# A change to a kernel

A Trainium2 kernel in raw Bass. Each change is traced through the code before it is run; then its result is given, and at the end why.

## The inputs

From the reference program:

~~~python
D_MODEL = 1024
BATCH = 1
SEQ = 256
DEPTH = 2
CHUNK = 64
Q_BLOCK = 128
N_A_LAYERS = DEPTH // 2
N_B_LAYERS = DEPTH - N_A_LAYERS
DIFF_HEADS = 8
DIFF_HEAD_DIM = D_MODEL // (2 * DIFF_HEADS)
DIFF_V_DIM = 2 * DIFF_HEAD_DIM
SB_HEADS = 16
SB_HEAD_DIM = D_MODEL // SB_HEADS
PEER_HEADS = 8
PEER_N_KEYS = 128
PEER_N_EXPERTS = PEER_N_KEYS * PEER_N_KEYS
PEER_TOPK = 16
PEER_QUERY_DIM = 128
PEER_HALF = PEER_QUERY_DIM // 2
PEER_TOKEN_BLOCK = 128
ROPE_THETA = 10000.0
LN_EPS = 1e-5
RMS_EPS = 1e-5
DEEPNORM_ALPHA = (2.0 * DEPTH) ** 0.25
DEEPNORM_BETA = (8.0 * DEPTH) ** -0.25
DEPTH_2 = 4
N_MIXERS = 3
D_FF = 4 * D_MODEL
RMS_EPS_2 = 1e-6
N_BUCKETS = 32
MAX_DISTANCE = 128
N_BIAS_HEADS = 16
A_HEADS = 16
A_HEAD_DIM = 64
IDX_HEADS = 8
IDX_DIM = 64
TOPK_MAX = 256
A_IN = A_HEADS * A_HEAD_DIM + 2 * A_HEAD_DIM + IDX_HEADS * IDX_DIM + IDX_DIM + IDX_HEADS
B_HEADS = 16
B_KV_HEADS = 4
B_HEAD_DIM = 64
WINDOW = 128
B_IN = (B_HEADS + 2 * B_KV_HEADS) * B_HEAD_DIM
def setup_inputs(seed=0):
    out = dict(first_inputs(seed))
    for name, value in second_inputs(seed + 1).items():
        if name != "x":
            out[name + "_2"] = value
    return out
def setup_inputs(seed=0):
    import zlib
    import numpy as np
    out = dict(_drawn_inputs(seed))
    spreads = {}
    factors = {'a_q_gain_2': 8.0,
     'a_k_gain_2': 8.0,
     'b_q_gain_2': 8.0,
     'b_k_gain_2': 8.0,
     'c_q_a_gain_2': 8.0,
     'c_kv_a_gain_2': 8.0,
     'c_q_gain_2': 8.0,
     'c_k_gain_2': 8.0}
    for name, (base, spread) in spreads.items():
        noise = np.random.default_rng([zlib.crc32(name.encode()), seed]).standard_normal(out[name].shape)
        drawn = base * np.exp(spread * noise) if base else spread * noise
        out[name] = __import__('jax').numpy.asarray(drawn.astype(out[name].dtype))
    for name, factor in factors.items():
        out[name] = (out[name] * factor).astype(out[name].dtype)
    return out
~~~

## The kernel

This version passes the check below. Parts that the changes do not touch are left out, as marked.

~~~python
import itertools
import math
from contextlib import ExitStack
import numpy as np
import concourse.bass as bass
from concourse import mybir
F32 = mybir.dt.float32
F32R = mybir.dt.float32r
U32 = mybir.dt.uint32
I32 = mybir.dt.int32
ALU = mybir.AluOpType
ACT = mybir.ActivationFunctionType
AX = mybir.AxisListType
P = 128
T = 256
NT = T // P
D = 1024
KB = D // P
BANK = 512
SLOTS = 4
SLOT_COLS = 512
FF = 4 * D
FB = FF // P
HD = 64
HEADS = 16
DIFF_V = 128
PEER_HEADS, PEER_KEYS, TOPK, SEL = 8, 128, 16, 128
# ... lines 28 to 60 left out
DIAGONALS = 4
# ... lines 62 to 69 left out
STICK_TURN, PIECE_COLS = 8, 256
# ... lines 71 to 102 left out
        at, width = CONST_COLS[name]
# ... lines 104 to 137 left out
        before = self.total
# ... lines 139 to 142 left out
        self.bank, self.filled, self.freed, self.free = bank, filled, freed, freed - 1
# ... lines 144 to 151 left out
def build(nc, A, out):
    es = ExitStack()
    with es:
# ... lines 155 to 207 left out
        sums = sb("sums", [P, 64])
# ... lines 209 to 216 left out
        keysT = heads_arena[:, KB * T + D:KB * T + 2 * D].rearrange("p (h k) -> p h k", h=PEER_HEADS)
        scores = y[:, :, 0:2048]
        peer_qT = heads_arena[:, 0:D].rearrange("p (b t) -> p b t", t=P)
# ... lines 220 to 249 left out
        psum = [es.enter_context(nc.psum_tensor(f"psum{b}", [P, BANK], F32)) for b in range(8)]
# ... lines 251 to 271 left out
        psum_filled = [sem(f"psum_filled{b}") for b in range(8)]
        psum_freed = [sem(f"psum_freed{b}") for b in range(8)]
# ... lines 274 to 338 left out
        def group(bank, times=1, fill=True):
            g = Group(bank, fills[bank] + 1, frees[bank] + 1)
            fills[bank] += times if fill else 0
            frees[bank] += times
            return g
# ... lines 344 to 472 left out
        class Stick:
            def __init__(self, t):
# ... lines 475 to 480 left out
                queries = column_pieces(A["w_q_b"][0], 0)
                self.k, self.q, self.v, self.pieces = [], [], [], []
                for n in range(4):
                    for kind, src in ((self.k, keys), (self.q, queries), (self.v, values)):
                        kind.append(Piece(src[n], len(self.pieces), banks[0]))
                        self.pieces.append(kind[-1])
                self.s = [group(4 + b % 2) for b in range(self.n)]
                self.later = [group((6, banks[1])[b % 2]) for b in range(self.n)]
                self.out = [group(7, fill=False) for _ in range(2)]
# ... lines 490 to 492 left out
                self.peer_q = [Piece(src, first + 4 + n, banks[n % 2]) for n, src in enumerate(column_pieces(A["peer_w_q"][1], 0))]
                self.scores = [group(4 + b) for b in range(4)]
            def heads(self, b):
                return range(4 * b, 4 * b + 4) if self.t == 0 else range(2 * b, 2 * b + 2)
        class Index:
            def __init__(self, t):
                self.t, self.used0 = t, relu_used.plan(IDX_HEADS)
                self.s = [group(4 + (u + 2) % 4) for u in range(IDX_HEADS)]
        class Mlp:
            def __init__(self, up, down):
# ... lines 503 to 517 left out
                self.up = [[group(4 + n % 2 * 2 + b, fill=False) for b in range(2)] for n in range(half)]
                self.down = [[group(2 * t + c, fill=False) for c in range(2)] for t in range(NT)]
# ... lines 520 to 527 left out
        def plan_mixed(w):
            return [group(2 * (w % NT) + half, fill=False) for half in range(2)]
# ... lines 530 to 538 left out
        def diff_block(t, n, bank):
            return (diff_chunks[n], 0, n * SLOT_COLS, SLOT_COLS, t, group(bank))
# ... lines 541 to 543 left out
        bias_row_group = group(5)
# ... lines 545 to 548 left out
        later_blocks = {2: diff_block(1, 2, 0)}
        diff_out_turn = maps_turned(0, (4, 5))
        diff_out_chunks = [halved_chunk(A["w_o_a"][0], 0, high_heads, high_heads_loaded, 16, None),
                           in_weights(A["w_o_a"][0], 1, 2, later_blocks[2][-1])]
        diff_out_blocks = [(c, 0, n * SLOT_COLS, SLOT_COLS, 0, group(1 + n)) for n, c in enumerate(diff_out_chunks)]
        later_blocks[3] = diff_block(1, 3, 3)
        peer_turn = Turn(turn_tile(x, xT, 0), (4, 5))
# ... lines 556 to 568 stand in the diff
            ln_root[run], ln_done[run] = root_asked.plan(), x_ready.plan() + 1
            if run == (0, 0):
                diff_root.append(root_asked.plan())
            if run == (3, 0):
                early_root = root_asked.plan()
        mixed = [plan_mixed(0)]
        second = Second()
        mixed.append(plan_mixed(1))
        stick = [Stick(0)]
        mixed.append(plan_mixed(2))
# ... lines 579 to 585 stand in the diff
            slot_release[slot] = (value_mixed.sem, picks[-1] + 1)
        early_normed = y[:, :, 2 * D:3 * D]
        early_in = TileProjection(chunks_laid_out(A["a_w_in"][0], A_IN), (0, 2, 3, 1), (0, 1, 2, 3))
        early_turn = Turn(turn_tile(early_normed, xT, 0), (4, 5))
        early_block = early_in.plan(0, 0)
        bias_groups = [group(4 + n % 4) for n in range(8)]
        class Layer:
# ... lines 593 to 635 left out
            def plan_window(self):
# ... lines 637 to 651 left out
                self.sink0 = sink_asked.plan(NT * HEADS // (BANK // HD))
                sink_given.plan(NT * HEADS // (BANK // HD))
# ... lines 654 to 727 left out
        def _(sp):
# ... lines 729 to 756 left out
            def load_keys(layer):
                sp.dma_start(keysT, A["peer_sub_keys"][layer]).then_inc(keys_loaded, 16)
# ... lines 759 to 790 left out
            load_chunks(peer_chunks)
            load_stick(second.o)
            load_stick(second.peer_q[0:2])
            load_ln(1)
            load_stick(second.peer_q[2:])
            scored = second.scores[3]
            sp.wait_ge(psum_filled[scored.bank], scored.filled)
            load_keys(1)
            for s in stick:
# ... lines 800 to 803 left out
                load_stick(s.peer_q[0:2])
                load_ln(3 if s.t == 0 else 5)
                load_stick(s.peer_q[2:])
            scored = stick[1].scores[3]
# ... lines 808 to 822 left out
            for t in range(NT):
                for half, g in enumerate(layers[-1].mlp.down[t]):
                    columns = slice(half * BANK, (half + 1) * BANK)
# ... lines 826 to 829 left out
        def _(pe):
            def bank_free(g):
                if g.free > 0:
                    pe.wait_ge(psum_freed[g.bank], g.free)
            def copied(g):
                pe.wait_ge(psum_freed[g.bank], g.freed)
            def turns(turn, first=0, last=None):
                for srcs, dst, g in turn.groups[first:last]:
                    bank_free(g)
                    rows = dst.shape[0]
                    for j, src in enumerate(srcs):
                        n = src.shape[0]
                        mm = pe.transpose(psum[g.bank][0:rows, j * P:j * P + n], src, identity[0:n, 0:n])
                    mm.then_inc(psum_filled[g.bank], 1)
            def project(blocks, block0=0, turned=None, source=xT, in_parts=False, second_half=None):
                slot_chunk = None
                for n, (c, c0, _, w, t, g) in enumerate(blocks):
# ... lines 847 to 849 left out
                    bank_free(g)
                    for k in range(c.rows):
                        if second_half and k == KB // 4:
                            second_half()
                        if n == 0 and turned and k % 4 == 0:
                            copied(turned[k // 4])
                        if in_parts and k % (KB // FIRST_PARTS) == 0:
                            pe.wait_ge(first_loaded[k * FIRST_PARTS // KB], 32)
# ... lines 858 to 867 stand in the diff
                mm.then_inc(psum_filled[g.bank], 1)
            def turn_normed(turn, n):
                pe.wait_ge(normed.sem, n + 1)
                turns(turn)
# ... lines 872 to 875 left out
            def map_scores(g, t, h, nk):
                rows = slice(HD * (h % 2), HD * (h % 2) + HD)
                pe.matmul(psum[g.bank][:, 0:nk], diff_q[t][rows, h // 2, :], diff_k[rows, h // 2, 0:nk], start=True, stop=True)\
                    .then_inc(psum_filled[g.bank], 1)
            def attend(att, kind, first=0, last=NT * HEADS, turn=None):
                q, k, v = heads_of(kind)
                for i in range(first, last + 4):
                    if i < last:
                        h, t, nk = unit(i)
                        g = att.s[i]
                        if kind == "latent":
# ... lines 887 to 889 left out
                            bank_free(g)
                            pe.matmul(psum[g.bank][:, 0:nk], q(h, t), k(h, nk), start=True, stop=True)\
                                .then_inc(psum_filled[g.bank], 1)
                        elif kind == "diff":
                            bank_free(g)
                            map_scores(g, t, h, nk)
                        elif i % 2 == 0:
                            bank_free(g)
                            pe.matmul(psum[g.bank][:, 0:2 * nk], qT[:, h // 2, t * P:(t + 1) * P], paired_keys(kind, h, nk),
                                      start=True, stop=True).then_inc(psum_filled[g.bank], 1)
                    if kind == "diff" and i == 2:
                        keep_clock(att.v[1], CLOCK_BRIDGE_START)
                    if first <= i - 2 < last:
# ... lines 903 to 906 left out
                        bank_free(g)
                        for b in range(t + 1):
                            mm = pe.transpose(psum[g.bank][:, b * P:(b + 1) * P], probs[:, u % 3, b * P:(b + 1) * P], identity)
                        mm.then_inc(psum_filled[g.bank], 1)
                    if first <= i - 4 < last:
# ... lines 912 to 915 left out
                        if u % att.per == 0:
                            bank_free(g)
                        at = u % att.per * att.dv
                        for b in range(t + 1):
                            mm = pe.matmul(psum[g.bank][:, at:at + att.dv], probsT[:, u % 3, b * P:(b + 1) * P], v(h, b),
                                           start=(b == 0), stop=(b == t))
                        mm.then_inc(unit_done.sem, 1)
            def piece_loaded_to(c):
                pe.wait_ge(piece_loaded[c.half], c.loaded)
                bank_free(c.group)
                return psum[c.group.bank]
            def turned_piece(c, t):
                to = piece_loaded_to(c)
                for j in range(2):
                    for k in range(KB):
                        mm = pe.matmul(to[:, j * P:(j + 1) * P], c.view[:, k, j * P:(j + 1) * P], xT[:, k, t * P:(t + 1) * P],
                                       start=(k == 0), stop=(k == KB - 1))
                mm.then_inc(psum_filled[c.group.bank], 1)
            def piece(c, t):
                to = piece_loaded_to(c)
                for k in range(KB):
                    mm = pe.matmul(to[:, 0:PIECE_COLS], xT[:, k, t * P:(t + 1) * P], c.view[:, k, :], start=(k == 0), stop=(k == KB - 1))
                mm.then_inc(psum_filled[c.group.bank], 1)
            def stick_scores(s, b):
# ... lines 940 to 943 left out
                for j in range(2):
# ... lines 945 to 947 left out
                    mm = pe.matmul(psum[g.bank][:, j * T:(j + 1) * T], stick_kT[:, pair, keys * P:(keys + 1) * P], stick_q[s.t][:, pair, :, :],
                                   start=(s.t > 0 and j == 0), stop=(s.t > 0 or j == 1))
                mm.then_inc(psum_filled[g.bank], 1)
            def stick_later(s, b):
# ... lines 952 to 955 left out
                if s.t == 0:
                    mm = pe.matmul(psum[g.bank][:, :], later, w, start=True, stop=True)
                else:
                    pe.matmul(psum[g.bank][:, T:2 * T], later, w[:, T:2 * T], start=True, stop=True)
                    pe.matmul(psum[g.bank][:, 0:T], later, w[:, 0:T], start=True, stop=False)
                    mm = pe.matmul(psum[g.bank][:, 0:T], ones, w[:, T:2 * T], start=False, stop=True)
                mm.then_inc(psum_filled[g.bank], 1)
            def stick_values(s, b):
# ... lines 964 to 968 left out
                for n, h in enumerate(heads):
                    to = psum[g.bank][HD * (h % 2):HD * (h % 2) + HD, h // 2 % 4 * P:(h // 2 % 4 + 1) * P]
                    for keys in range(s.t + 1):
                        mm = pe.matmul(to, y[:, keys, 2 * D + h * HD:2 * D + (h + 1) * HD], e[:, n if s.t == 0 else 2 * keys + n, :],
                                       start=(keys == 0), stop=(keys == s.t))
                mm.then_inc(unit_done.sem, 1)
            def stick_step(s, pair):
# ... lines 976 to 989 left out
                for j, first in enumerate(STICK_AT[t]):
# ... lines 991 to 999 left out
                    if pair == first + 6:
                        copied(s.v[(2 * j + 1 if t == 0 else j)].group)
                        for b in both:
                            stick_values(s, b)
            def late_step(s, pair):
# ... lines 1005 to 1013 left out
                if QUERY_PIECES <= pair < QUERY_PIECES + 4:
                    if pair == QUERY_PIECES:
                        copied(s.peer_turn.last)
                    turned_piece(s.peer_q[pair - QUERY_PIECES], t)
                if pair == QUERY_SCORES:
                    pe.wait_ge(keys_loaded, s.keys)
                    for c in s.peer_q:
                        copied(c.group)
                    scores_of(s.scores)
            def second_step(s, pair):
                c, _, _, w, t, g = s.block
                if pair < KB // 2:
                    if pair == 0:
                        bank_free(g)
                    for k in (2 * pair, 2 * pair + 1):
                        mm = pe.matmul(psum[g.bank][:, 0:w], xT[:, k, t * P:(t + 1) * P], c.columns(k, 0, w),
                                       start=(k == 0), stop=(k == KB - 1))
                    if pair == KB // 2 - 1:
                        mm.then_inc(psum_filled[g.bank], 1)
# ... lines 1033 to 1035 left out
                for j, first in enumerate(SECOND_AT):
                    turned = s.turned[j]
                    if pair == first:
# ... lines 1039 to 1041 left out
                        for m, g in enumerate(s.s[j]):
                            bank_free(g)
                            map_scores(g, t, 2 * j + m, T)
                    if pair == first + 2:
                        pe.wait_ge(probs_ready.sem, s.probs0 + 2 * j + 2)
                        bank_free(turned)
                        for m in range(2):
                            for b in range(NT):
                                mm = pe.transpose(psum[turned.bank][:, (2 * m + b) * P:(2 * m + b + 1) * P],
                                                  second_probs[2 * (j % 2) + m][:, b * P:(b + 1) * P], identity)
                        mm.then_inc(psum_filled[turned.bank], 1)
                    if pair == first + 4:
                        copied(turned)
                        g = s.values[j // 2]
                        if j % 2 == 0:
                            bank_free(g)
                        for m in range(2):
                            at = (j % 2 * 2 + m) * DIFF_V
                            for b in range(NT):
                                mm = pe.matmul(psum[g.bank][:, at:at + DIFF_V], second_probsT[j % 2][:, 2 * m + b, :],
                                               y[:, b, 2 * D + j * DIFF_V:2 * D + (j + 1) * DIFF_V], start=(b == 0), stop=(b == NT - 1))
                        mm.then_inc(unit_done.sem, 1)
                if pair == SECOND_O_TURN:
                    pe.wait_ge(in_ready.sem, diff_in0 + 4)
                    turns(s.o_turn)
            def first_queries():
# ... lines 1068 to 1085 stand in the diff
                    mm.then_inc(psum_filled[g.bank], 1)
            def mix(w, pair):
                if pair == 0:
                    for g in mixed[w]:
                        bank_free(g)
                for k in (2 * pair, 2 * pair + 1):
# ... lines 1092 to 1094 left out
                    for half, g in enumerate(mixed[w]):
                        mm = pe.matmul(psum[g.bank][:, :], diagonal[:, n % DIAGONALS, :], row[:, D + half * BANK:D + (half + 1) * BANK],
                                       start=(k == 0), stop=(k == SEL - 1))
                    mm.then_inc(value_mixed.sem, 1)
            def early_input(l, pair):
                if pair == EARLY_TURN:
                    turn_normed(l.x_turn[0], l.normed0)
                if EARLY_CHUNK <= pair < EARLY_CHUNK + KB // 2:
                    c, c0, _, w, t, g = l.in0[0][0]
                    if pair == EARLY_CHUNK:
                        pe.wait_ge(weight_loaded[c.slot], c.loaded)
                        bank_free(g)
                        for d in l.x_turn[0].done:
                            copied(d)
                    for k in (2 * (pair - EARLY_CHUNK), 2 * (pair - EARLY_CHUNK) + 1):
                        mm = pe.matmul(psum[g.bank][:, 0:w], xT[:, k, t * P:(t + 1) * P], c.view[:, k, c0:c0 + w],
                                       start=(k == 0), stop=(k == KB - 1))
                    if pair == EARLY_CHUNK + KB // 2 - 1:
                        mm.then_inc(psum_filled[g.bank], 1)
            def experts():
                for w in range(WINDOWS):
                    for pair in range(PAIRS_IN_TILE):
# ... lines 1117 to 1122 left out
                        if w < WINDOWS - 1:
                            late_step(late[w], pair)
                        mix(w, pair)
            def keep_clock(g, n):
                bank_free(g)
                for _ in range(n):
                    pe.matmul(psum[g.bank][:, :], identity, const[:, 0:BANK], start=True, stop=True)
            def index_scores(index):
                t = index.t
                for h, g in enumerate(index.s):
                    half = slice(HD * (h % 2), HD * (h % 2) + HD)
                    bank_free(g)
                    pe.matmul(psum[g.bank][:, 0:(t + 1) * P], qT[half, KB + h // 2, t * P:(t + 1) * P],
                              kT[half, 1, 0:(t + 1) * P], start=True, stop=True).then_inc(psum_filled[g.bank], 1)
            PARTS = ((0, 0), (0, 1), (1, 0))
            def mlp(l):
# ... lines 1139 to 1141 left out
                def up(n, q, i=0):
                    piece_ready(q, i)
                    w = [m.piece("up", part) for part in split_piece[q % SPLIT_SLOTS]]
                    for b, g in enumerate(m.up[n]):
                        pe.wait_ge(psum_freed[g.bank], i + g.free)
                        for k in range(KB):
# ... lines 1148 to 1151 left out
                            mm = pe.matmul(psum[g.bank][:, 0:T], w[1][:, k, b * P:(b + 1) * P], split_x[0][:, k, :],
                                           start=False, stop=(k == KB - 1))
                    mm.then_inc(piece_used.sem, 1)
# ... lines 1155 to 1163 left out
                def up_second(n, q):
                    w = [m.piece("up", part) for part in split_piece[q % SPLIT_SLOTS]]
                    for b, g in enumerate(m.up[n]):
                        for k in range(KB):
# ... lines 1168 to 1170 left out
                            mm = pe.matmul(psum[g.bank][:, 0:T], w[1][:, k, b * P:(b + 1) * P], split_x[0][:, k, :],
                                           start=False, stop=(k == KB - 1))
                    mm.then_inc(piece_used.sem, 1)
                def halves_of(g, t):
                    return psum[g.bank][:, 0:2 * T].rearrange("p (a t) -> p a t", a=2)[:, :, t * P:(t + 1) * P]
                def down_tile(n, q, t):
                    h, w = split_hidden[n % 2], [m.piece("down", part) for part in split_piece[q % SPLIT_SLOTS]]
                    first, last = n == 0, n == PIECES // 2 - 1
                    for half in range(2):
# ... lines 1180 to 1182 left out
                        for k in range(PIECE_FF // P):
                            for a, c in PARTS:
                                mm = pe.matmul(psum[g.bank][:, :], h[a][:, k, t * P:(t + 1) * P],
# ... lines 1186 to 1262 left out
            def attended_out(l, t):
                groups = l.att.v[t * HEADS // l.att.per:(t + 1) * HEADS // l.att.per]
# ... lines 1265 to 1293 left out
            pe.matmul(psum[bias_row_group.bank][0:HEADS, 0:384], rel_bias[0:N_BUCKETS, :],
                      const_at("bucket_of")[0:N_BUCKETS, :], start=True, stop=True)\
                .then_inc(psum_filled[bias_row_group.bank], 1)
# ... lines 1297 to 1313 left out
            for n, g in enumerate(bias_groups):
                bank_free(g)
                pe.matmul(psum[g.bank][:, :], const_at("flip"), bias_mirrored[:, 2 * n:2 * n + 2, :], start=True, stop=True)\
                    .then_inc(psum_filled[g.bank], 1)
# ... lines 1318 to 1329 left out
        def _(act):
            def filled(g):
                act.wait_ge(psum_filled[g.bank], g.filled)
            def turns(turn, scales=None, first=0, last=None):
                for n, (srcs, dst, g) in enumerate(turn.groups[first:last]):
                    filled(g)
                    w = srcs[0].shape[0]
                    src = psum[g.bank][0:dst.shape[0], 0:w * len(srcs)].rearrange("p (b t) -> p b t", t=w)
                    act.activation(dst, src, ACT.Copy, scale=scales[n] if scales else 1.0).then_inc(psum_freed[g.bank], 1)
            def outputs(blocks, to):
                for _, _, at, w, t, g in blocks:
                    filled(g)
                    act.activation(to(t, at, w), psum[g.bank][:, 0:w], ACT.Copy).then_inc(psum_freed[g.bank], 1)
# ... lines 1343 to 1345 left out
            def exps(att, sink0=None, first=0, last=NT * HEADS):
                for u in range(first, last):
                    h, t, nk = unit(u)
                    act.wait_ge(psum_freed[att.s[u].bank], att.s[u].freed)
                    if u >= 3:
                        act.wait_ge(psum_filled[att.t[u - 3].bank], att.t[u - 3].filled)
# ... lines 1352 to 1363 left out
            def stick_exps_of_scores(s, batches):
                ws = [stick_w[b % 2] for b in batches]
                for b, w in zip(batches, ws):
                    if b >= 2:
                        filled(s.later[b - 2])
                        act.wait_ge(psum_freed[s.s[b - 2].bank], s.s[b - 2].freed)
                    filled(s.s[b])
# ... lines 1371 to 1385 left out
            def stick_outputs(s, half):
                act.wait_ge(unit_done.sem, s.done0 + (half + 1) * s.n // 2)
                g = s.out[half]
                act.activation(stick_oT[s.t][:, 4 * half:4 * half + 4, :], psum[g.bank][:, :].rearrange("p (b t) -> p b t", t=P),
                               ACT.Copy).then_inc(psum_freed[g.bank], 1)
            def stick_piece(s, n, kind):
                t, g = s.t, (s.k, s.q, s.v)[kind][n].group
                filled(g)
                src = psum[g.bank][:, 0:PIECE_COLS]
                pairs = src.rearrange("p (b t) -> p b t", t=P)
                if kind == 0:
                    last = act.activation(stick_kT[:, 2 * n:2 * n + 2, t * P:(t + 1) * P], pairs, ACT.Copy)
                elif kind == 1:
                    for r in range(2):
                        rows = slice(HD * r, HD * r + HD)
                        last = act.activation(stick_q[t][rows, 2 * n:2 * n + 2, r, :], pairs[rows, :, :], ACT.Copy, scale=HD ** -0.5)
# ... lines 1402 to 1412 stand in the diff
                if pair == STICK_TURN + 1:
                    turns(s.x_turn)
                if pair - 1 in STICK_PIECES:
                    stick_piece(s, *divmod(STICK_PIECES.index(pair - 1), 3))
# ... lines 1417 to 1426 left out
            def late_step(s, pair):
# ... lines 1428 to 1431 left out
                if QUERY_PIECES < pair <= QUERY_PIECES + 4:
                    n = pair - QUERY_PIECES - 1
                    g = s.peer_q[n].group
                    filled(g)
                    act.activation(peer_qT[:, 2 * n:2 * n + 2, :], psum[g.bank][:, 0:PIECE_COLS].rearrange("p (b t) -> p b t", t=P),
                                   ACT.Copy).then_inc(psum_freed[g.bank], 1)
                if pair == QUERY_SCORES + 1:
                    scores_of(s.scores, s.t)
            def second_step(s, pair):
                if pair == SECOND_COPY:
                    outputs([s.block], to_y)
# ... lines 1443 to 1455 left out
            def gate(w, h):
                e = slice(h * TOPK, (h + 1) * TOPK)
                act.wait_ge(gate_asked.sem, w * PEER_HEADS + h + 1)
                act.activation(gates[:, e], gates[:, e], ACT.Exp, accum_out=row_sum[:, h:h + 1]).then_inc(gate_given.sem, 1)
# ... lines 1460 to 1463 left out
            def diagonals(i):
                act.wait_ge(weights_ready.sem, i + 1)
                for n in (2 * i, 2 * i + 1):
                    k = n % SEL
                    if n >= DIAGONALS:
                        act.wait_ge(value_mixed.sem, n - DIAGONALS + 1)
# ... lines 1470 to 1493 stand in the diff
                    squares(0, y[:, 0, D:2 * D])
                if pair == EARLY_ROOT_IN + 1:
                    root(l.root["n0"], 1)
                if pair == EARLY_CHUNK + KB // 2:
                    outputs(l.in0[0], to_y)
            def experts():
                for w in range(WINDOWS):
                    for pair in range(PAIRS_IN_TILE):
# ... lines 1502 to 1513 left out
                        if w <= NT:
                            late_step(late[w], pair)
                        if pair % PAIRS == ROUTE_AT[-1] and h + 2 < PEER_HEADS:
                            gate(w, h + 2)
                        if w <= NT and pair in GATE_NEXT:
                            gate(w + 1, GATE_NEXT.index(pair))
# ... lines 1520 to 1523 left out
            def relus(index):
                nk = (index.t + 1) * P
                for h, g in enumerate(index.s):
                    filled(g)
# ... lines 1528 to 1531 left out
            def high_part(m, q, i=0):
# ... lines 1533 to 1538 left out
                act.activation(split_piece[n][0][:, :], raw_piece[n], ACT.Copy).then_inc(high_ready.sem, 1)
            def split_input(l, t):
                for j, (_, dst, g) in enumerate(l.mlp_turn[t].groups):
                    act.wait_ge(psum_freed[g.bank], g.freed)
                    act.activation(split_x[0][:, 4 * j:4 * j + 4, t * P:(t + 1) * P], dst, ACT.Copy).then_inc(x_high.sem, 1)
            def mlp(l):
                m = l.mlp
                def hidden_high_part(n, i=0):
# ... lines 1547 to 1549 left out
                    for b, g in enumerate(m.up[n]):
                        act.activation(hidden[:, n % 2, b * T:(b + 1) * T], psum[g.bank][:, T:2 * T], ACT.Copy).then_inc(hidden_copied.sem, 1)
# ... lines 1552 to 1554 left out
                    act.activation(split_hidden[n % 2][0][:, :, :], squared[:, n % 2, :].rearrange("p (b t) -> p b t", t=T), ACT.Copy)\
# ... lines 1556 to 1582 left out
            def to_y(t, at, w):
# ... lines 1584 to 1600 left out
            def mirrored_back(first, last):
                for n in range(first, last):
                    g = bias_groups[n]
                    filled(g)
                    act.activation(bias8[:, 2 * n:2 * n + 2, :], psum[g.bank][:, :].rearrange("p (h k) -> p h k", h=2),
                                   ACT.Copy, scale=HD ** 0.5).then_inc(psum_freed[g.bank], 1)
# ... lines 1607 to 1646 left out
            def latent(l):
# ... lines 1648 to 1656 left out
                def keys(t, first=0, last=None):
                    for _, _, at, w, _, g in l.kv_blocks[t][first:last]:
# ... lines 1659 to 1663 left out
                        act.activation(k96[:, t, h * QK:(h + n) * QK].rearrange("p (h d) -> p h d", d=QK)[:, :, 0:NOPE],
                                       src[:, :, 0:NOPE], ACT.Copy).then_inc(psum_freed[g.bank], 1)
# ... lines 1666 to 1728 left out
        def _(dve):
# ... lines 1730 to 1740 left out
            def filled(g):
                dve.wait_ge(psum_filled[g.bank], g.filled)
            def copied(g):
                dve.wait_ge(psum_freed[g.bank], g.freed)
# ... lines 1745 to 1774 left out
            def attend(att, kind, mask0=None, sink0=None, first=0, last=NT * HEADS, between=None):
                scale = QK ** -0.5 if kind == "latent" else HD ** -0.5
                for i in range(first, last + 5):
                    if between:
                        between(i - first)
                    if i < last:
                        h, t, nk = unit(i)
                        filled(att.s[i])
# ... lines 1783 to 1798 left out
                    if first <= i - 2 < last:
                        u = i - 2
                        _, _, nk = unit(u)
                        filled(att.t[u])
# ... lines 1803 to 1806 left out
                    if u >= first and (u + 1) % att.per == 0:
# ... lines 1808 to 1817 left out
                        dve.tensor_tensor(to[:, t, at:at + BANK].rearrange("p (n d) -> p n d", d=att.dv),
# ... lines 1819 to 1821 left out
            def add_to_x(blocks, scale):
                for _, _, at, w, t, g in blocks:
                    filled(g)
# ... lines 1825 to 1827 left out
            def layer_norm(k, t):
# ... lines 1829 to 1835 left out
                then(dve.tensor_scalar(x[:, t, :], x[:, t, :], mean_var[:, t, 0:1], rstd[:, 0:1], ALU.subtract, ALU.mult))
                yield
                then(dve.tensor_tensor(x[:, t, :], x[:, t, :], ln_gb[:, 0, :], ALU.mult))
                yield
                dve.tensor_tensor(x[:, t, :], x[:, t, :], ln_gb[:, 1, :], ALU.add).then_inc(x_ready.sem, 1)
# ... lines 1841 to 1847 stand in the diff
                    found = [mark(dve.max(v[:, n:n + 8], row)) for row, v, _ in chains]
                    for (row, v, i), m in zip(chains, found):
                        need(m)
                        last = mark(dve.max_index(i[:, n:n + 8], v[:, n:n + 8], row))
                    need(last)
                def taken(chains):
                    for row, v, _ in chains:
                        last = mark(dve.match_replace(row, v[:, 0:8], row, TAKEN))
                    need(last)
                keys = [(s[c], tops[:, h, c, :], places[:, h, c, :]) for c in range(2)]
                best_eight(keys, 0)
                taken(keys)
                yield
                best_eight(keys, 8)
                candidates = cand
                ids = top_if[:, h * 2 * TOPK:(h + 1) * 2 * TOPK].rearrange("p (c k) -> p c k", c=2)
                mark(dve.tensor_copy(ids, places[:, h, :, :]))
                then(dve.tensor_tensor(candidates.rearrange("p (a b) -> p a b", a=TOPK), each(tops[:, h, 0, :], TOPK),
                                       over(tops[:, h, 1, :], TOPK), ALU.add))
                yield
                best = slice(h * TOPK, (h + 1) * TOPK)
                pairs = [(candidates, best_v[:, best], best_i[:, best])]
                best_eight(pairs, 0)
                taken(pairs)
                best_eight(pairs, 8)
                dve.tensor_scalar(gates[:, best], best_v[:, best], best_v[:, h * TOPK:h * TOPK + 1], None, ALU.subtract)\
                    .then_inc(gate_asked.sem, 1)
                yield
                for c, (op, amount) in enumerate(((ALU.logical_shift_right, 4), (ALU.bitwise_and, 15))):
                    last = mark(dve.tensor_single_scalar(part_i[:, c * TOPK:(c + 1) * TOPK], best_i[:, best], amount, op))
                need(last)
                then(dve.tensor_copy(part_f, part_i))
                m = match.rearrange("p (c r a) -> p c r a", c=2, a=TOPK)
                then(dve.tensor_tensor(match.rearrange("p (r a) -> p r a", a=TOPK), each(part_f, TOPK),
                                       over(const_at("iota"), 2 * TOPK), ALU.is_equal))
                then(dve.tensor_tensor(m, m, ids.unsqueeze(2).broadcast_to([P, 2, TOPK, TOPK]), ALU.mult))
                then(dve.tensor_reduce(numbers, match.rearrange("p (r a) -> p r a", a=TOPK), AX.X, ALU.add))
                dve.scalar_tensor_tensor(expert[:, t, best], numbers[:, 0:TOPK], float(PEER_KEYS), numbers[:, TOPK:2 * TOPK],
                                         ALU.mult, ALU.add).then_inc(routed.sem, 1)
                dve.wait_ge(routed.sem, w * PEER_HEADS + h + 1)
# ... lines 1888 to 1904 left out
            def add_mixed(w):
                dve.wait_ge(value_mixed.sem, (w + 1) * SEL)
                for half, g in enumerate(mixed[w]):
                    part = x[:, w % NT, half * BANK:(half + 1) * BANK]
# ... lines 1909 to 1960 left out
            def turns_with_gain(turn, column):
                for n, (srcs, dst, g) in enumerate(turn.groups):
                    filled(g)
# ... lines 1964 to 1974 left out
            def rope(block, first=0, last=SLOT_COLS // HD, done=None):
# ... lines 1976 to 1996 left out
            def second_step(s, pair):
                for at, n, half in SECOND_ROPES:
                    if pair == at:
                        block, heads = later_blocks[1] if n == 1 else s.block, SLOT_COLS // HD // 2
# ... lines 2001 to 2004 left out
                for j, first in enumerate(SECOND_AT):
                    turned, probsT = s.turned[j], second_probsT[j % 2]
                    if pair == first + 2:
                        if j >= 2:
                            filled(s.turned[j - 2])
                        for m, g in enumerate(s.s[j]):
                            u = HEADS + 2 * j + m
                            filled(g)
# ... lines 2013 to 2015 left out
                    if pair == first + 4:
                        filled(turned)
# ... lines 2018 to 2028 left out
            def experts():
                def whole(steps):
                    for _ in steps:
                        pass
                whole(sublayer_norm(0))
                rope(later_blocks[2])
                dve.wait_ge(x_loaded, 16)
# ... lines 2036 to 2045 stand in the diff
                second_norm = sublayer_norm(second.t)
                for w in range(WINDOWS):
                    for pair in range(PAIRS_IN_TILE):
                        i, (h, at) = w * PAIRS_IN_TILE + pair, divmod(pair, PAIRS)
# ... lines 2050 to 2064 left out
                        if w <= NT:
                            late_step(late[w], pair)
                            if pair == STICK_NORM_STEPS[0]:
                                norm = layer_norm(*late[w].norm)
# ... lines 2069 to 2072 left out
                        if h + 2 < PEER_HEADS:
                            if at == 0:
                                steps = route(w, h + 2)
# ... lines 2076 to 2088 left out
                whole(layer_norm(3, 1))
# ... lines 2090 to 2113 left out
            def queries(l, t, done=None):
                copied((l.in0 if t == 0 else l.in1)[1][-1][-1])
                normalise(y[:, t, 0:D].rearrange("p (n d) -> p n d", d=HD), HEADS, HD, l.root[f"q{t}"], (), RMS_EPS_2,
                          sq_at(t, HEADS, HD), done=done)
# ... lines 2118 to 2264 left out
            def selected(l):
                queries(l, 0, prepared.sem)
# ... lines 2267 to 2272 left out
                queries(l, 1, prepared.sem)
                select(1)
            def window(l):
# ... lines 2276 to 2279 left out
                queries(l, 1, prepared.sem)
# ... lines 2281 to 2320 left out
        def _(pool):
            def gathers(w):
                rows = A["peer_uv"].rearrange("l e d -> (l e) d")
                for k in range(SEL):
# ... lines 2325 to 2329 left out
                    elif n in ring_free:
                        pool.wait_ge(psum_filled[ring_free[n].bank], ring_free[n].filled)
# ... lines 2332 to 2432 left out
~~~

## The check

Each version is built for the chip and then run in the instruction-level simulator with its race detector on. The run must end, and the outputs must be finite and agree with the reference within bounds. A version can fail by a data race, a semaphore race, a deadlock, NaN or inf, wrong values, a read of memory that it has not written, or a refusal by the build. The simulator fills memory that was never written with NaN and refuses most reads of bytes that still belong to an earlier tile.

## Change 1, to the kernel above

~~~diff
--- before.py
+++ after.py
@@ -556,13 +556,13 @@
         released = diff_out_blocks[0][-1]
         peer_chunks = [halved_chunk(A["peer_w_q"][0], 0, high_heads, high_heads_loaded, 32, (psum_filled[released.bank], released.filled)),
                        in_weights(A["peer_w_q"][0], 1, 3, later_blocks[3][-1])]
-        peer_q = [group(6)]
-        peer_scores = [group(0), group(1)]
+        peer_q = [group(6), group(7)]
+        peer_scores = [group(0), group(1), group(5)]
         for n, bank in ((4, 2), (5, 3), (1, 4)):
             later_blocks[n] = diff_block(1, n, bank)
         peer_q.append(group(7))
         peer_scores += [group(5), group(6)]
-        ring_free = {0: diff_out_blocks[1][-1], 2: later_blocks[4][-1], 4: later_blocks[5][-1], 6: later_blocks[1][-1], 8: peer_q[1]}
+        ring_free = {0: diff_out_blocks[1][-1], 2: later_blocks[4][-1], 4: later_blocks[5][-1], 6: later_blocks[1][-1], 8: peer_q[2]}
         ln_root, ln_done = {}, {}
         diff_root = [root_asked.plan()]
         for run in LN_RUNS:
@@ -579,7 +579,8 @@
         stick.append(Stick(1))
         mixed.append(plan_mixed(3))
         late = [second] + stick
-        scores_at = [peer_scores] + [s.scores for s in late]
+        scores_at = [[peer_scores[0]] + [peer_scores[2]] * 3 + [peer_scores[4]] * 4]
+        scores_at += [[s.scores[1]] * 4 + [s.scores[3]] * 4 for s in late]
         slot_release[0] = half_release[1 - stick[1].peer_q[0].half]
         for slot, buffers in ((1, (6, 7)), (2, (0, 1)), (3, (8, 9))):
             picks = [n for n in range(WINDOWS * SEL) if n % GATHER_SLOTS in buffers]
@@ -858,10 +859,10 @@
                         mm = pe.matmul(psum[g.bank][:, 0:w], source[:, block0 + k, t * P:(t + 1) * P],
                                        c.columns(k, c0, w), start=(k == 0), stop=(k == c.rows - 1))
                     mm.then_inc(psum_filled[g.bank], 1)
-            def query_chunk(c, g):
+            def query_chunk(c, g, first=0, last=SLOT_COLS // P):
                 pe.wait_ge(c.sem, c.loaded)
                 bank_free(g)
-                for j in range(SLOT_COLS // P):
+                for j in range(first, last):
                     for k in range(KB):
                         mm = pe.matmul(psum[g.bank][:, j * P:(j + 1) * P], c.columns(k, j * P, P),
                                        xT[:, k, 0:P], start=(k == 0), stop=(k == KB - 1))
@@ -1068,18 +1069,25 @@
                 pe.wait_ge(x_ready.sem, ln_done[0, 0])
                 turns(peer_turn)
                 copied(peer_turn.last)
-                query_chunk(peer_chunks[0], peer_q[0])
+                query_chunk(peer_chunks[0], peer_q[0], 0, 1)
                 pe.wait_ge(keys_loaded, 16)
                 copied(peer_q[0])
-                scores_of(peer_scores[0:2])
+                bank_free(peer_scores[0])
+                for c in range(2):
+                    mm = pe.matmul(psum[peer_scores[0].bank][:, c * P:(c + 1) * P], peer_qT[c * HD:(c + 1) * HD, 0, :],
+                                   keysT[c * HD:(c + 1) * HD, 0, :], start=True, stop=True)
+                mm.then_inc(psum_filled[peer_scores[0].bank], 1)
+                query_chunk(peer_chunks[0], peer_q[1], 1)
+                copied(peer_q[1])
+                scores_of(peer_scores[1:3], 0, 1)
                 project([later_blocks[n] for n in (4, 5, 1)])
-                query_chunk(peer_chunks[1], peer_q[1])
-                copied(peer_q[1])
-                scores_of(peer_scores[2:4], 4)
-            def scores_of(groups, head0=0):
+                query_chunk(peer_chunks[1], peer_q[2])
+                copied(peer_q[2])
+                scores_of(peer_scores[3:5], 4)
+            def scores_of(groups, head0=0, first=0):
                 for b, g in enumerate(groups):
                     bank_free(g)
-                    for j in range(4):
+                    for j in range(first, 4):
                         h, c = head0 + b // 2 * 4 + j, b % 2
                         mm = pe.matmul(psum[g.bank][:, j * P:(j + 1) * P], peer_qT[c * HD:(c + 1) * HD, h, :],
                                        keysT[c * HD:(c + 1) * HD, h, :], start=True, stop=True)
@@ -1402,11 +1410,11 @@
                 else:
                     last = act.activation(y[:, t, 2 * D + n * PIECE_COLS:2 * D + (n + 1) * PIECE_COLS], src, ACT.Copy)
                 last.then_inc(psum_freed[g.bank], 1)
-            def scores_of(groups, t, head0=0):
+            def scores_of(groups, t, head0=0, first=0):
                 for b, g in enumerate(groups):
                     filled(g)
                     at = (b % 2 * PEER_HEADS + head0 + b // 2 * 4) * PEER_KEYS
-                    act.activation(scores[:, t, at:at + BANK], psum[g.bank][:, :], ACT.Copy)\
+                    act.activation(scores[:, t, at + first * PEER_KEYS:at + BANK], psum[g.bank][:, first * PEER_KEYS:BANK], ACT.Copy)\
                         .then_inc(psum_freed[g.bank], 1)
             def stick_step(s, pair):
                 t = s.t
@@ -1470,24 +1478,32 @@
                     act.activation(diagonal[:, n % DIAGONALS, :], identity, ACT.Copy, scale=weight[:, k:k + 1])\
                         .then_inc(diagonal_ready.sem, 1)
             def first_queries():
-                def queries(n):
+                def queries(n, first, last):
                     g = peer_q[n]
                     filled(g)
-                    act.activation(peer_qT[:, 4 * n:4 * n + 4, :], psum[g.bank][:, :].rearrange("p (b t) -> p b t", b=4),
+                    act.activation(peer_qT[:, first:last, :],
+                                   psum[g.bank][:, first % 4 * P:(first % 4 + last - first) * P].rearrange("p (b t) -> p b t", t=P),
                                    ACT.Copy).then_inc(psum_freed[g.bank], 1)
                 root(ln_root[0, 0], 1)
                 outputs([later_blocks[3]], to_y)
                 turns(peer_turn)
-                queries(0)
+                queries(0, 0, 1)
+                g = peer_scores[0]
+                filled(g)
+                first_head = scores[:, 0, :].rearrange("p (c h k) -> p c h k", c=2, k=PEER_KEYS)[:, :, 0, :]
+                act.activation(first_head, psum[g.bank][:, 0:2 * P].rearrange("p (c k) -> p c k", c=2), ACT.Copy)\
+                    .then_inc(psum_freed[g.bank], 1)
+                queries(1, 1, 4)
+                scores_of(peer_scores[1:3], 0, 0, 1)
+                gate(0, 0)
+                outputs([later_blocks[4]], to_y)
                 act.wait_ge(angle_ready, 1)
                 act.activation(ang[:, :, 2, 0:ROPE], ang[:, :, 1, 0:ROPE], ACT.Sin).then_inc(sine_ready, 1)
-                scores_of(peer_scores[0:2], 0)
-                gate(0, 0)
-                outputs([later_blocks[n] for n in (4, 5)], to_y)
+                outputs([later_blocks[5]], to_y)
                 gate(0, 1)
                 outputs([later_blocks[1]], to_y)
-                queries(1)
-                scores_of(peer_scores[2:4], 0, 4)
+                queries(2, 4, 8)
+                scores_of(peer_scores[3:5], 0, 4)
             def early_input(l, pair):
                 if pair == EARLY_SQUARES:
                     act.wait_ge(x_ready.sem, ln_done[3, 0])
@@ -1841,7 +1857,7 @@
                 dve.wait_ge(x_ready.sem, ln_done[k, t])
             def route(w, h):
                 t = w % NT
-                copied(scores_at[w][1 if h < 4 else 3])
+                copied(scores_at[w][h])
                 tops, places = (a.rearrange("p (h c k) -> p h c k", c=2, k=TOPK) for a in (top_v, top_i))
                 s = [scores[:, t, (c * PEER_HEADS + h) * PEER_KEYS:(c * PEER_HEADS + h + 1) * PEER_KEYS] for c in range(2)]
                 def best_eight(chains, n):
@@ -2036,10 +2052,10 @@
                 add_to_x(diff_out_blocks, ALPHA)
                 whole(layer_norm(0, 0))
                 rope(later_blocks[3])
+                whole(route(0, 0))
                 angles()
                 dve.tensor_tensor(small_at("c_k_gain")[:, 0:NOPE], small_at("c_k_gain")[:, 0:NOPE], small_at("c_q_gain")[:, 0:NOPE], ALU.mult)
                 then(dve.tensor_scalar(neg_sink[:, :], small_at("b_sinks"), -1.0, None, ALU.mult))
-                whole(route(0, 0))
                 whole(route(0, 1))
                 shares(0, 0)
                 shares(0, 1)
~~~

### Trace

1. The diff, in order.
 - Planning: `peer_q` gains a bank 7 group, giving banks 6, 7, 7. `peer_scores` becomes banks 0, 1, 5, 5, 6. `ring_free[8]` becomes `peer_q[2]`.
 - `scores_at`: now a list of eight groups per window.
 - PE `query_chunk`: gains `first` and `last`.
 - PE `first_queries`: head 0 query into bank 6; its two score products into bank 0 columns 0:256; heads 1-3 into bank 7, then scores into banks 1 and 5; the second chunk into bank 7, then scores into 5 and 6.
 - PE and ACT `scores_of`: gain `first`.
 - ACT `first_queries`: narrower copies, a new `first_head` copy, and the Sin moved behind `gate(0, 0)`.
 - DVE: `route` waits on `scores_at[w][h]`; `route(0, 0)` moves before `angles()`.

2. Do group numbers match issue order on each bank?
 - Bank 6: `peer_q[0]`, then `peer_scores[4]`. PE issues them so.
 - Bank 7: `peer_q[1]`, `peer_q[2]`, same order.
 - Bank 5: the `peer_turn` group, `peer_scores[2]`, `peer_scores[3]`, same order.
 - Banks 0 and 1: one use each, as before.
 - `project` takes banks 2, 3, 4 as before.
 Each group gets one `psum_filled` and one `psum_freed` increment. The `first_head` copy frees bank 0, `queries(1, 1, 4)` and `queries(2, 4, 8)` free bank 7, and `scores_of` frees 1, 5, 5, 6. The counts agree with `times=1`.

3. Query extents. `query_chunk(..., 0, 1)` runs j=0 and fills bank 6 columns 0:128. `queries(0, 0, 1)` reads 0:(0+1)*128 and writes `peer_qT[:, 0:1, :]`. The second call runs j=1, 2, 3 and fills bank 7 columns 128:512. `queries(1, 1, 4)` reads 128:(1+3)*128=512 into heads 1:4. The last runs j=0..3, and `queries(2, 4, 8)` reads 4%4*128=0 to 512. No unwritten PSUM column is read, and the shapes match at 1, 3 and 4 blocks.

4. Score extents. `scores[:, 0, :]` has 2048 columns = 2*8*128, so `first_head` is [P, 2, 128] at columns 0:128 and 1024:1152. `scores_of(..., 0, 0, 1)` writes 128:512 from bank 1 and 1152:1536 from bank 5, and PE wrote columns 128:512 of each. The last pair writes 512:1024 and 1536:2048. Could ACT's copy of heads 1-3 race with `route(0, 0)`, which reads and replaces head 0? The byte ranges are disjoint.

5. DVE waits. h=0 waits on `peer_scores[0]`. h=1..3 wait on bank 5's first group, which ACT copies after bank 1; ACT is strict FIFO. h=4..7 wait on `peer_scores[4]`, copied last. For later windows the list gives `s.scores[1]` four times and `s.scores[3]` four times, exactly the old choice. Closed.

6. A cycle? PE waits for ACT's copy of `peer_q[0]`, then fills bank 0. ACT copies bank 0, so DVE can run `route(0, 0)`, which raises `gate_asked`. ACT meanwhile needs banks 7, 1, 5 from PE, which depend only on `copied(peer_q[1])`. Then `gate(0, 0)` passes, `outputs([later_blocks[4]], to_y)` needs PE's `project`, and `angle_ready` comes from DVE's `angles()` after the route. The route's printed steps wait on neither the sine nor a gate result. No cycle appears.

7. Formerly Sin preceded the copies that `route(0, 0)` waited on; now it follows them. That matters only if `ang` shares bytes with route scratch. The allocation of `ang` is left out, so nothing is concluded.

8. `ring_free[8]`: the gather that overwrites the second query chunk must follow `peer_q[2]`, whose fill is attached to the last product of `peer_chunks[1]`. Correct renumbering. Any unprinted release that names `peer_q[0]` for the first chunk cannot be judged.

9. The new head 0 products need a look at their neighbours on TensorE:
 `for c in range(2): mm = pe.matmul(psum[peer_scores[0].bank][:, c * P:(c + 1) * P], peer_qT[c * HD:(c + 1) * HD, 0, :], keysT[c * HD:(c + 1) * HD, 0, :], ...)`.
 c=0: operands on partitions 0:64, output bank 0 columns 0:128, all 128 partitions. c=1: operands on partitions 64:128, output bank 0 columns 128:256, all 128 partitions. Both contractions are 64 deep, so they sit in different row tiles of the array.

10. Are the two writes kept apart? The columns differ, but the bank is the same and all four quadrants are shared. Nothing stands between them: `bank_free` comes before the loop, and the only increment follows c=1. The Trainium skill's PSUM page says different row tiles cannot access one PSUM bank at the same time, that software must synchronise them, and that two such writes into one bank × quadrant raise a collision. Its TensorE page says matmuls in distinct row groups start about 4 ns apart and run together. FIFO start and end does not separate them, since 128 columns of streaming overlap.

11. Do the other half-depth products show the same pairing? `scores_of` puts c=`b % 2`, so a bank holds four products of one half and the other half goes to another bank: banks 1/5 and 5/6 here. `index_scores` alternates halves with the bank. `second_step` puts `map_scores` for m=0 and m=1 into separate groups of `s.s[j]`. `stick_values` differs by output partitions, with full-depth operands. Only the new head 0 pair mixes row halves within one bank back to back.

12. `start=True` on both clears `has_written` twice. Neither accumulates afterwards, so sequential values would be right; the fault is the simultaneous bank access.

13. Weighing: indices, counts, ranges and waits close. The row-tile pair in bank 0 is met early, on every schedule, with no ordering between its two writes. The `ang` and half-slot questions rest on unseen lines and rank below. The expected failure is a PSUM bank conflict reported at the head 0 scores. The remaining doubt is whether the detector reports a conflict inside one engine.

Verdict before the run: it fails with a data race (chance of passing: 33 in 100).

### Result

The version failed with a data race.

~~~text
PsumBankConflict: PSUM bank conflict (core 0): PE WRITE(psum0) and the earlier PE WRITE(psum0) both use PSUM bank 0, partitions 0-31, and nothing orders them: the earlier instruction is PE instruction #173 and engine PE is only synchronized with PE instructions through #172. PSUM collision: two Tensor Engine matmuls from different row tiles (stationary operands at SBUF partitions 0 and 64, tiling mode 64x128) write the same PSUM bank quadrant (partitions 0-127 and 0-127) without ordering. The PE array runs different row tiles of one tiling mode concurrently; on trn2 this is NRT error 1004 (PSUM_COLLISION) at 4 or more fp32 columns per matmul and silently wrong sums at 1-2 columns.
Prior Instruction I-847 :  PE Matmult wait:S[psum_freed0]>=8 out=[dt.float32@psum0_set:[[512, 128], [1, 128]]] in=[dt.float32@heads_arena_53_set+3072:[[8192, 64], [1, 128]], dt.float32@heads_arena_53_set:[[8192, 64], [1, 128]]] start_tensor_calc=True stop_tensor_calc=True tile_size=(64, 128) tile_position=(0, 0) 
Current Instruction I-848 :  PE Matmult out=[dt.float32@psum0_set+128:[[512, 128], [1, 128]]] in=[dt.float32@heads_arena_53_set+527360:[[8192, 64], [1, 128]], dt.float32@heads_arena_53_set+524288:[[8192, 64], [1, 128]]] start_tensor_calc=True stop_tensor_calc=True tile_size=(64, 128) tile_position=(64, 0)  update:S[psum_filled0]++1
~~~

## Trying a fix

Steps 9 and 10 found it: I-847 is c=0 (row tile 0, `psum0_set`), I-848 is c=1 (row tile 64, `psum0_set+128`). Bank 6, already drained by `copied(peer_q[0])`, can take c=1 without another PE wait; its copy needs its own group.

~~~diff
--- before.py
+++ after.py
@@ -559,4 +559,5 @@
         peer_q = [group(6), group(7)]
         peer_scores = [group(0), group(1), group(5)]
+        first_scores = [peer_scores[0], group(6)]
         for n, bank in ((4, 2), (5, 3), (1, 4)):
             later_blocks[n] = diff_block(1, n, bank)
@@ -580,5 +581,5 @@
         mixed.append(plan_mixed(3))
         late = [second] + stick
-        scores_at = [[peer_scores[0]] + [peer_scores[2]] * 3 + [peer_scores[4]] * 4]
+        scores_at = [[first_scores[1]] + [peer_scores[2]] * 3 + [peer_scores[4]] * 4]
         scores_at += [[s.scores[1]] * 4 + [s.scores[3]] * 4 for s in late]
         slot_release[0] = half_release[1 - stick[1].peer_q[0].half]
@@ -1073,9 +1074,9 @@
                 pe.wait_ge(keys_loaded, 16)
                 copied(peer_q[0])
-                bank_free(peer_scores[0])
-                for c in range(2):
-                    mm = pe.matmul(psum[peer_scores[0].bank][:, c * P:(c + 1) * P], peer_qT[c * HD:(c + 1) * HD, 0, :],
-                                   keysT[c * HD:(c + 1) * HD, 0, :], start=True, stop=True)
-                mm.then_inc(psum_filled[peer_scores[0].bank], 1)
+                for c, g in enumerate(first_scores):
+                    bank_free(g)
+                    pe.matmul(psum[g.bank][:, 0:P], peer_qT[c * HD:(c + 1) * HD, 0, :],
+                              keysT[c * HD:(c + 1) * HD, 0, :], start=True, stop=True)\
+                        .then_inc(psum_filled[g.bank], 1)
                 query_chunk(peer_chunks[0], peer_q[1], 1)
                 copied(peer_q[1])
@@ -1489,9 +1490,9 @@
                 turns(peer_turn)
                 queries(0, 0, 1)
-                g = peer_scores[0]
-                filled(g)
-                first_head = scores[:, 0, :].rearrange("p (c h k) -> p c h k", c=2, k=PEER_KEYS)[:, :, 0, :]
-                act.activation(first_head, psum[g.bank][:, 0:2 * P].rearrange("p (c k) -> p c k", c=2), ACT.Copy)\
-                    .then_inc(psum_freed[g.bank], 1)
+                for c, g in enumerate(first_scores):
+                    filled(g)
+                    at = c * PEER_HEADS * PEER_KEYS
+                    act.activation(scores[:, 0, at:at + PEER_KEYS], psum[g.bank][:, 0:P], ACT.Copy)\
+                        .then_inc(psum_freed[g.bank], 1)
                 queries(1, 1, 4)
                 scores_of(peer_scores[1:3], 0, 0, 1)
~~~

The two row tiles now write banks 0 and 6. Bank 6 is planned and issued as `peer_q[0]`, head 0, `peer_scores[4]`, with one fill and one free each, and `route(0, 0)` waits for the later of the two ACT copies. The count risk is small. The larger risk is a second fault hidden so far: `ang` beside route scratch, or a left-out release that names `peer_q[1]`. Chance of passing: 72 in 100.

The patched version failed with a data race.

~~~text
RaceCondition: Single-core race (core 0)
WRITE(heads_arena_53) without proper synchronization with prior op READ(heads_arena_53) which is PE instruction #175, but this WRITE is only synchronized with PE instructions through #174.
Prior Instruction I-852 :  PE Matmult wait:S[psum_freed7]>=3 out=[dt.float32@psum7_set+128:[[512, 128], [1, 128]]] in=[dt.float32@xT_51_set:[[2048, 128], [1, 128]], dt.float32@heads_arena_53_set+4224:[[8192, 128], [1, 128]]] start_tensor_calc=True stop_tensor_calc=False tile_size=(128, 128) tile_position=(0, 0) 
Current Instruction I-11195 : DVE TensorTensor out=[dt.float32@heads_arena_53_set+4096:[[8192, 128], [1, 256]]] in=[dt.float32@heads_arena_53_set+4608:[[8192, 128], [1, 16], [0, 16]], dt.float32@heads_arena_53_set+4624:[[8192, 128], [0, 16], [1, 16]]] op=AluOpType.add  update:S[dve_step]++1
~~~

### A second try, on top of the first

The bank conflict is gone; a fault it hid now shows. PE #175, I-852, is the first product of `query_chunk(peer_chunks[0], peer_q[1], 1)`: it writes bank 7 from column 128 and reads arena columns 4224:4352. DVE I-11195, the `candidates` sum of `route(0, 0)`, writes 4096:4352. The route scratch thus lies on the first query chunk, likely more of it than `cand`. Before the change one `query_chunk` read all four column blocks before any score existed. Now head 0's scores come after block 0 alone, so DVE is ordered only through #174, the c=1 score product, and may overwrite weights that heads 1-3 still need. DVE must wait for the fill of `peer_q[1]`, attached to the last read of the chunk. A wait before the whole route also covers the scratch whose places are left out.

~~~diff
--- before.py
+++ after.py
@@ -2054,4 +2054,5 @@
                 whole(layer_norm(0, 0))
                 rope(later_blocks[3])
+                filled(peer_q[1])
                 whole(route(0, 0))
                 angles()
~~~

The fill follows every read of the first chunk, and PE reaches it without anything from `route(0, 0)`, so no cycle forms. The next bank 7 fill is later on PE than the counted one, so the count is safe. Head 0 still need not wait for the scores of heads 1-3. `ang` beside route scratch, and left-out releases that name `peer_q[1]`, remain the risks. Chance of passing: 77 in 100.

The patched version passed the check.

The passing run confirms that both reports are gone once `filled(peer_q[1])` precedes `route(0, 0)`; it does not prove each hunk alone, and the patched version was not run on a chip. Both faults are cured. Given up is the overlap of head 0's search with the remaining products of the first query chunk. Of the weights that were still to be read, the printed offsets show scratch only on head 1's; for heads 2 and 3 the try guessed at left-out lines.

## Why change 1 failed

The deciding rule is in the Trainium skill's PSUM page and in the first message: different row tiles may not write the same quadrant of one bank at once, and software must order them. Before the change `scores_of` protected the lines, with each half in its own bank. The failing version would harm a chip by both sources: PSUM_COLLISION, error 1004, at 4 or more fp32 columns, and these have 128 (not run).

The second fault has its own rule: bytes that TensorE still has to read may not be reused by VectorE until a wait covers the last read. ACT's copy of head 0's scores proves only that block 0 was read. Formerly the copies that `route(0, 0)` waited on came after all four blocks, so the score wait covered the chunk as well. Splitting `query_chunk` removed that cover. Separate banks leave it missing, because the conflict is in SBUF.

The trace in hindsight. The forecast was right by the first real cause, and steps 9 and 10 decided it. It missed the second fault. Step 5 calls the DVE waits closed, and step 13 says that ranges and waits close, but both looked only at the scores; the wait of `route(0, 0)` did not cover the later reads of `peer_chunks[0]`, whose bytes hold route scratch. Step 4 compared only the bytes of `scores`. Step 7 asked about scratch beside `ang`, not beside the chunk.

Step 5 is also false in "bank 5's first group": `bias_row_group` and a `peer_turn` group use bank 5 earlier, so the group meant is `peer_scores[2]`. Step 11 says a bank holds four products of one half, but `scores_of(peer_scores[1:3], 0, 1)` runs j=1..3, so bank 1 and that use of bank 5 hold three each; the separation of the halves still holds. Step 6 says banks 7, 1 and 5 depend only on `copied(peer_q[1])`, but the bank 7 products are issued before that wait, and each of the three also passes its own `bank_free`.

The first result settles step 13's doubt: the detector does report a conflict between two PE matmuls. Both the later Sin and `peer_q[2]` in `ring_free` remain in the patched version, so the simulator does not object there; that settles nothing for a chip.

To carry over. When a change puts matmuls of less than full depth side by side in one PSUM bank, compare the start partitions of their operands. Disjoint columns do not separate two row tiles of one tiling mode that write the same quadrants; each needs its own bank, or a wait or an explicit drain between them. When a change splits a product so that a consumer starts earlier, check also which buffers the consumer's scratch reuses: its old wait may have covered reads that now come later.
